# A change to a kernel

A Trainium2 kernel in Tile. Each change is traced through the code before it is run; then its result is given, and at the end why.

## The inputs

From the reference program:

~~~python
D_MODEL = 1024
BATCH = 1
SEQ = 1024
DEPTH = 2
DEC_BATCH = 8
DEC_SEQ = 1
PAST_LEN = 1024
PAGE_SIZE = 128
N_EVEN = (DEPTH + 1) // 2
N_ODD = DEPTH // 2
EPS = 1e-6
CONV_K = 4
ATT_HEADS = 8
ATT_HD = 64
ATT_W = ATT_HEADS * ATT_HD
ROT_DIM = ATT_HD // 4
ROPE_THETA = 500000.0
DILATION_PATTERNS = ((128, 1), (512, 4), (2048, 16))
WIN_MAX = max(w for w, _ in DILATION_PATTERNS)
SSD_HEADDIM = 64
SSD_INNER = D_MODEL
SSD_HEADS = SSD_INNER // SSD_HEADDIM
SSD_GROUPS = 2
SSD_STATE = 128
SSD_CHUNK = 128
SSD_CONV_CH = SSD_INNER + 2 * SSD_GROUPS * SSD_STATE
EVEN_SPLITS = (ATT_W, ATT_W, ATT_W, ATT_W, SSD_INNER, SSD_CONV_CH, SSD_HEADS)
EVEN_IN = sum(EVEN_SPLITS)
EVEN_MIX = ATT_W + SSD_INNER
MLSTM_INNER = 2 * D_MODEL
MLSTM_HEADS = 8
MLSTM_HD = MLSTM_INNER // MLSTM_HEADS
MLSTM_CHUNK = 128
ODD_SPLITS = (MLSTM_INNER, MLSTM_INNER, MLSTM_INNER, MLSTM_INNER, MLSTM_HEADS, MLSTM_HEADS, MLSTM_INNER)
ODD_IN = sum(ODD_SPLITS)
~~~

The reference program's inputs, by name, type and shape:

~~~text
x_prompt: float32 [1, 1024, 1024]
x_sample: float32 [8, 1, 1024]
cache_attn_k: float32 [1, 8, 1024, 8, 64]
cache_attn_v: float32 [1, 8, 1024, 8, 64]
state_ssd_conv: float32 [1, 8, 3, 1536]
state_ssd: float32 [1, 8, 16, 64, 128]
state_mlstm_conv: float32 [1, 8, 3, 4096]
state_mlstm_c: float32 [1, 8, 8, 256, 256]
state_mlstm_n: float32 [1, 8, 8, 256]
state_mlstm_m: float32 [1, 8, 8]
norm_w: float32 [2, 1024]
final_norm_w: float32 [1024]
w_in_even: float32 [1, 1024, 4624]
w_out_even: float32 [1, 1536, 1024]
ssd_conv_w: float32 [1, 4, 1536]
ssd_conv_b: float32 [1, 1536]
ssd_dt_bias: float32 [1, 16]
ssd_a_log: float32 [1, 16]
ssd_d: float32 [1, 16]
ssd_norm_w: float32 [1, 1024]
w_in_odd: float32 [1, 1024, 10256]
w_out_odd: float32 [1, 2048, 1024]
mlstm_conv_w: float32 [1, 4, 4096]
mlstm_conv_b: float32 [1, 4096]
mlstm_igate_b: float32 [1, 8]
mlstm_fgate_b: float32 [1, 8]
mlstm_norm_w: float32 [1, 2048]
~~~

## The kernel

This version passes the check below. Parts that the changes do not touch are left out, as marked.

~~~python
from collections import deque
from contextlib import ExitStack
import concourse.bass as bass
from concourse import mybir
F32 = mybir.dt.float32
F32R = mybir.dt.float32r
AF = mybir.ActivationFunctionType
ALU = mybir.AluOpType
AX = mybir.AxisListType
PSUM = bass.MemoryType.PSUM
DRAM = bass.MemoryType.DRAM
T = 1032
NP = 1024
NS = 8
CH = 344
W1 = 388
SLABS0 = 15
SLABS1 = 15
PS_MM = 3
EPS = 1e-6
PIECES = ((0, 256), (256, 256), (512, 520))
LOG1P = [1.0, 1.0 / 3, 1.0 / 5, 1.0 / 7, 1.0 / 9, 1.0 / 11, 1.0 / 13, 1.0 / 15]
def body(ctx, tc, I, O):
    nc = tc.nc
    V, A, G, PE = nc.vector, nc.scalar, nc.gpsimd, nc.tensor
    mult, add, sub, mx, mn = ALU.mult, ALU.add, ALU.subtract, ALU.max, ALU.min
    load = nc.sync.dma_start
    store = nc.sync.dma_start
    def pool(name, bufs=1, stack=ctx, **kw):
        return stack.enter_context(tc.tile_pool(name=name, bufs=bufs, **kw))
# ... lines 31 to 38 left out
    def scope(tag, slabs):
        st = ctx.enter_context(ExitStack())
        cur["stack"] = st
        cur["cst"] = pool("cst" + tag, 1, st)
        cur["sm"] = pool("sm" + tag, 2, st)
        cur["slab"] = pool("slab" + tag, slabs, st)
        return st
    def S(name, dt=F32):
        return cur["slab"].tile([128, 1040], dt, tag="S", name=name)
    def XS(name, dt=F32R):
        return xpool.tile([128, 1040], dt, tag="X", name=name)
    def EP(name, dt=F32):
        return cur["ep"].tile([128, 1040], dt, tag="E", name=name)
    def SM(name, shape, bufs=2, dt=F32):
        return cur["sm"].tile(shape, dt, tag=name, name=name, bufs=bufs)
    def MM(name="mm"):
        return ps.tile([128, 512], F32, tag="mm", name=name, bufs=PS_MM)
    def X(name="ax"):
        return ps.tile([128, 512], F32, tag="ax", name=name, bufs=8 - PS_MM)
    def TMP(name="tmp"):
        return tmpp.tile([128, 520], F32, tag="tmp", name=name)
    def D(name, shape):
        return dr.tile(shape, F32, name=name)
    def C(name, shape, src=None, p=None):
        t = (p or cur["cst"]).tile(shape, F32, name=name)
        if src is not None:
            load(t, src)
        return t
    def split(hi, lo, src, eng=V):
        A.copy(hi, src)
        eng.tensor_tensor(lo, src, hi.bitcast(F32), sub)
    def wsplit(src, n, th, tl, eng=V):
        raw = rawp.tile([128, 1040], F32, tag="raw", name="raw")
        load(raw[:, :n], src)
        split(th[:, :n], tl[:, :n], raw[:, :n], eng)
        return th, tl
    def mm3(out, terms):
        n = 3 * len(terms)
        i = 0
        for ah, al, bh, bl in terms:
            for l, r in ((ah, bh), (ah, bl), (al, bh)):
                PE.matmul(out, l, r, start=i == 0, stop=i == n - 1)
                i += 1
    class Weights:
        def __init__(self, srcs, engs=(V,)):
            self.engs = deque(engs)
            self.srcs = deque(srcs)
            self.ready = deque()
        def fetch(self):
            if self.srcs:
                src, n = self.srcs.popleft()
                p = cur["w"]
                th = p.tile([128, 1024], F32R, tag="wh", name="wh")
                tl = p.tile([128, 1024], F32R, tag="wl", name="wl")
                self.ready.append(wsplit(src, n, th, tl, self.engs[0]))
                self.engs.rotate(-1)
        def next(self, ahead=1):
            while len(self.ready) <= ahead and self.srcs:
                self.fetch()
            return self.ready.popleft()
    def proj_c(w, xh, xl, c):
        p = MM("pf")
        cs = slice(c * CH, (c + 1) * CH)
        terms = []
        for k in range(8):
            ws = slice(k * 128, (k + 1) * 128)
            terms.append((w[0][:, ws], w[1][:, ws], xh[k][:, cs], xl[k][:, cs]))
        mm3(p[:, :CH], terms)
        return p
    layer0 = scope("0", SLABS0)
    xs0 = [S(f"x{k}") for k in range(8)]
    for k in range(8):
        load(xs0[k][:, 0:256], I["xT"][:, k, 0:256])
    ident = C("ident", [128, 128], I["ident"], gcst)
    normw = C("normw", [128, 2, 8], I["normw"], gcst)
    ones = C("ones", [128, 128], None, gcst)
    G.memset(ones, 1.0)
# ... lines 116 to 120 left out
    def stat_r(acc, n, scale, post):
        p = X("pst")
        r = smg.tile([128, 8], F32, tag="str", name="str")
        cols = [(o, min(128, n - o)) for o in range(0, n, 128)]
        for j, (o, w) in enumerate(cols):
            PE.matmul(p[:w, j : j + 1], acc[:, o : o + w], ones[:, 0:1], start=True, stop=True)
        nb = n // 128
        for m, js in ((128, slice(0, nb)), (n % 128, slice(nb, nb + 1))):
            if m:
                rs = r[:m, js]
                V.tensor_scalar(rs, p[:m, js], scale, EPS, mult, add)
                G.tensor_tensor(rs, rs, mhalf[:m, js], ALU.pow)
                if post != 1.0:
                    V.tensor_scalar(rs, rs, post, None, mult)
        return r
    def r_bcast(r, n):
        out = []
        for c0 in range(0, n, 512):
            p = X("prb")
            for o in range(c0, min(n, c0 + 512), 128):
                w = min(128, n - o)
                dg = smg.tile([128, 128], F32, tag="dg", name="dg")
                V.tensor_scalar(dg[:w, :w], ident[:w, :w], r[:w, o // 128 : o // 128 + 1], None, mult)
                PE.matmul(p[:, o - c0 : o - c0 + w], ones[:w, :], dg[:w, :w], start=True, stop=True)
            out.append((c0, min(512, n - c0), p))
        return out
    def hsum(acc, src, first):
        if first:
            A.activation(acc, src, AF.Square)
        else:
            n = src.shape[-1]
            q = TMP("sq")
            A.activation(q[:, :n], src, AF.Square)
            V.tensor_tensor(acc, acc, q[:, :n], add)
    def scaled(t, src, wcol, pbs):
        for o, w, p in pbs:
            V.scalar_tensor_tensor(t[:, o : o + w], src[:, o : o + w], wcol, p[:, :w], mult, mult)
    def sink(src, wcol, pbs, hi, lo, eng=V, xs=None):
        n = src.shape[-1]
        t = TMP("xnt")
        scaled(t, src, wcol, pbs)
        split(hi, lo, t[:, :n], eng)
        if xs is not None:
            split(xs[:, 0:8], xs[:, 8:16], t[:, 512:520])
    def pairs(tiles):
        return lambda k, c0, w: tiles[k // 2][:, (k % 2) * 520 + c0 : (k % 2) * 520 + c0 + w]
    def gate_c(w, xh, xl, c, dst):
        p = proj_c(w, xh, xl, c)
        th = TMP("gth")
        A.activation(th[:, :CH], p[:, :CH], AF.Tanh, scale=0.5)
        V.scalar_tensor_tensor(dst, th[:, :CH], 1.0, p[:, :CH], add, mult)
    def conv_c(w, xh, xl, c, raw, samp):
        p = proj_c(w, xh, xl, c)
        if c < 2:
            A.copy(raw[:, 3 + c * CH : 3 + (c + 1) * CH], p[:, :CH])
        else:
            A.copy(raw[:, 3 + 2 * CH : 3 + NP], p[:, : CH - 8])
            V.tensor_copy(samp, p[:, CH - 8 : CH])
    def conv_tail(raw, o, w4, b1, tail):
        V.tensor_scalar(o[:, :NP], raw[:, 0:NP], w4[:, 0:1], b1, mult, add)
        for j in range(1, 4):
            V.scalar_tensor_tensor(o[:, :NP], raw[:, j : j + NP], w4[:, j : j + 1], o[:, :NP], mult, add)
        G.tensor_scalar(tail, raw[:, NP : NP + 3], 1.0, None, mult)
        A.activation(raw[:, :NP], o[:, :NP], AF.Tanh)
        V.scalar_tensor_tensor(o[:, :NP], raw[:, :NP], 1.0, o[:, :NP], add, mult)
    def conv_raw():
        raw = S("craw")
        G.memset(raw[:, 0:3], 0.0)
        return raw
    def conv_sample(raws, hist, w, b, n, outconv):
        y = SM("csy", [128, 12, 8], 1)[:, :n]
        t = SM("cst", [128, 12, 8], 1)[:, :n]
        def wb(j):
            return w[:, :, j : j + 1].broadcast_to([128, n, 8])
        V.tensor_tensor(y, hist[:, :, 0, :], wb(0), mult)
        for j in range(1, 4):
            src = hist[:, :, j, :] if j < 3 else raws
            V.tensor_tensor(t, src, wb(j), mult)
            V.tensor_tensor(y, y, t, add)
        V.tensor_tensor(y, y, b.unsqueeze(2).broadcast_to([128, n, 8]), add)
        A.activation(t, y, AF.Tanh)
        V.scalar_tensor_tensor(t, t, 1.0, y, add, mult)
# ... lines 203 to 205 left out
    def softplus_neg(x, n, neg):
# ... lines 207 to 210 left out
        A.activation(e, e, AF.Exp, scale=-1.0)
        V.tensor_scalar(a, e, 2.0, None, add)
        V.reciprocal(a, a)
        V.tensor_tensor(e, e, a, mult)
        V.tensor_tensor(u, e, e, mult)
        V.tensor_scalar(a, u, LOG1P[7], None, mult)
        for c in LOG1P[6:0:-1]:
            V.scalar_tensor_tensor(a, a, c, u, add, mult)
        V.scalar_tensor_tensor(a, a, LOG1P[0], e, add, mult)
        if neg:
            V.tensor_scalar(x, x, 0.0, None, mn)
            V.scalar_tensor_tensor(x, a, -2.0, x, mult, add)
        else:
            V.tensor_scalar(x, x, 0.0, None, mx)
            V.scalar_tensor_tensor(x, a, 2.0, x, mult, add)
    xh = [XS(f"xh{k}") for k in range(8)]
    xl = [XS(f"xl{k}") for k in range(8)]
    w1stack = ctx.enter_context(ExitStack())
    w1p = pool("w1p", 5, w1stack)
    def w1_fetch(g, j):
        th = w1p.tile([128, 2 * W1], F32R, tag="w1h", name="w1h")
        tl = w1p.tile([128, 2 * W1], F32R, tag="w1l", name="w1l")
        return wsplit(I["w1"][g, j], 2 * W1, th, tl)
    w1q = deque((g, j) for g in range(4) for j in range(4))
    w1r = deque(w1_fetch(*w1q.popleft()) for _ in range(2))
    for c0, n in PIECES[1:]:
        for k in range(8):
            load(xs0[k][:, c0 : c0 + n], I["xT"][:, k, c0 : c0 + n])
    for c0, n in PIECES:
        acc = TMP("acc")[:, :n]
        cs = slice(c0, c0 + n)
        for k in range(8):
            hsum(acc, xs0[k][:, cs], k == 0)
        pbs = r_bcast(stat_r(acc, n, 1.0 / 1024, 1.0), n)
        for k in range(8):
            sink(xs0[k][:, cs], normw[:, 0, k : k + 1], pbs, xh[k][:, cs], xl[k][:, cs])
        if c0 == 0:
            w1r.extend(w1_fetch(*w1q.popleft()) for _ in range(2))
    rot_c = C("rot_c", [128, 9, 16], I["rot_c"])
    rot_s = C("rot_s", [128, 9, 16], I["rot_s"])
    amask = S("amask")
    load(amask[:, :1024], I["amask"])
    dtr = C("dtr", [128, 9, 16])
    G.memset(dtr, 0.0)
    scw = C("scw", [128, 12, 4], I["scw"])
    scb = C("scb", [128, 12], I["scb"])
    G.tensor_scalar(scw, scw, 0.5, None, mult)
    G.tensor_scalar(scb, scb, 0.5, None, mult)
    dsk = C("dsk", [128, 8], I["dsk"])
    snw = C("snw", [128, 8], I["snw"])
    qd = D("qd", [8, 512])
    kd = D("kd", [8, 512])
    vd = D("vd", [8, 512])
    ad = D("ad", [4, 128, NP])
    zd = D("zd", [12, 128, T])
    aT = [None] * 4
    qT = [None] * 4
    kT = [None] * 4
    vt = [None] * 4
    side = deque()
    def pump(n=1):
        for _ in range(n):
            if side:
                side.popleft()()
    att_state = {}
    def att_a(g, i, h):
        n = 128 * (i + 1)
        hs = slice(h * 64, h * 64 + 64)
        P = S("P")
        st = SM("ast", [128, 4], 4)
# ... lines 281 to 292 left out
    def att_b(g, i, h):
        n = 128 * (i + 1)
        nb = -(-n // 512)
        hs = slice(h * 64, h * 64 + 64)
        P, st = att_state.pop((g, i, h))
        if h == 0:
            att_state["ao"] = SM("ao", [128, 128])
        ao = att_state["ao"]
        PT = S("PT")
# ... lines 302 to 324 left out
    def att_pump(n, limit):
        for _ in range(n):
            k = att_state.setdefault("pos", 0)
            if k > limit * 16 or k > len(att_seq):
                return
            if k < len(att_seq) and k < limit * 16:
                att_a(*att_seq[k])
            elif k < len(att_seq):
                return
            if k > 0:
                att_b(*att_seq[k - 1])
            att_state["pos"] = k + 1
    def qkv_block(g, b, wp):
        m = 128 if b < 8 else 8
        c0 = b * 128
        p = MM("pq")
        terms = []
        for k in range(8):
            wv = slice((k % 2) * W1, (k % 2) * W1 + W1)
            terms.append((xh[k][:, c0 : c0 + m], xl[k][:, c0 : c0 + m], wp[k // 2][0][:, wv], wp[k // 2][1][:, wv]))
        mm3(p[:m, :W1], terms)
        qk = SM("qk", [128, 4, 64], 3)
        A.copy(qk[:m].rearrange("p a b -> p (a b)"), p[:m, 0:256])
        V.tensor_copy(dtr[:m, b, 4 * g : 4 * g + 4], p[:m, 384:388])
        ra = SM("ra", [128, 4, 16])
        cb = rot_c[:m, b : b + 1, :].broadcast_to([m, 4, 16])
        s1 = rot_s[:m, b : b + 1, 0:8].broadcast_to([m, 4, 8])
        s2 = rot_s[:m, b : b + 1, 8:16].broadcast_to([m, 4, 8])
        G.tensor_tensor(ra[:m, :, 0:8], qk[:m, :, 8:16], s1, mult)
        G.tensor_tensor(ra[:m, :, 8:16], qk[:m, :, 0:8], s2, mult)
        G.tensor_tensor(qk[:m, :, 0:16], qk[:m, :, 0:16], cb, mult)
        G.tensor_tensor(qk[:m, :, 0:16], qk[:m, :, 0:16], ra[:m], add)
        if b < 8:
            V.tensor_copy(vt[g][:, c0 : c0 + 128], p[:, 256:384])
            store(O["ak"][c0 : c0 + 128, g * 128 : g * 128 + 128], qk[:, 2:4, :].rearrange("p a b -> p (a b)"))
            return qk
        gs = slice(g * 128, g * 128 + 128)
        vs = SM("vs", [8, 128])
        A.copy(vs, p[:8, 256:384])
        store(O["aks"][:, gs], qk[:8, 2:4, :].rearrange("p a b -> p (a b)"))
        store(O["avs"][:, gs], vs)
        store(qd[:, gs], qk[:8, 0:2, :].rearrange("p a b -> p (a b)"))
        store(kd[:, gs], qk[:8, 2:4, :].rearrange("p a b -> p (a b)"))
        store(vd[:, gs], vs)
    def qk_T(g, b, qk):
        c0 = b * 128
        pt = X("pqk")
        for j in range(2):
            PE.transpose(pt[:, j * 128 : j * 128 + 128], qk[:, 2 * j : 2 * j + 2, :].rearrange("p a b -> p (a b)"), ident)
        A.activation(qT[g][:, c0 : c0 + 128], pt[:, 0:128], AF.Copy, scale=-0.125)
        V.tensor_copy(kT[g][:, c0 : c0 + 128], pt[:, 128:256])
    for g in range(4):
        while len(w1r) < 4:
            w1r.append(w1_fetch(*w1q.popleft()))
        wp = [w1r.popleft() for _ in range(4)]
        qT[g], kT[g], vt[g] = S("qT"), S("kT"), S("vt")
        prev = None
        for b in range(9):
            qk = qkv_block(g, b, wp)
            if prev is not None:
                qk_T(g, b - 1, prev)
            prev = qk
            if b == 7 and w1q:
                w1r.append(w1_fetch(*w1q.popleft()))
            att_pump(2, g)
        store(
            O["av"].rearrange("(b p) f -> p b f", p=128)[:, :, g * 128 : g * 128 + 128],
            vt[g][:, :1024].rearrange("p (b f) -> p b f", b=8),
        )
    w1stack.close()
    wstack0 = ctx.enter_context(ExitStack())
    cur["w"] = pool("wp0", 2, wstack0)
    cur["ep"] = pool("ep0", 3, wstack0)
    wq0 = Weights([(I["wf"][f], 1024) for f in range(24)])
    dtb = C("dtb", [128, 16], I["dtb"].partition_broadcast(128))
    alog = C("alog", [128, 16], I["alog"].partition_broadcast(128))
    dtf = dtr.rearrange("p a b -> p (a b)")
    dta = C("dta", [128, 9, 16])
    dtaf = dta.rearrange("p a b -> p (a b)")
    acum = C("acum", [128, 128])
    nacum = C("nacum", [128, 128])
    wl = C("wl", [128, 128])
    dec = C("dec", [128, 128])
    acd = D("acd", [128, 128])
    def dt_prep():
        V.tensor_tensor(dtr, dtr, dtb.unsqueeze(1).broadcast_to([128, 9, 16]), add)
        softplus_neg(dtf, 144, False)
        A.activation(alog, alog, AF.Exp)
        V.tensor_scalar(alog, alog, -1.0, None, mult)
        V.tensor_tensor(dta, dtr, alog.unsqueeze(1).broadcast_to([128, 9, 16]), mult)
        pac = X("pac")
        PE.matmul(pac[:, 0:128], tri, dtaf[:, 0:128], start=True, stop=True)
# ... lines 417 to 424 left out
        act_sb = smg.tile([128, 128], F32, tag="dg", name="act_sb")
# ... lines 426 to 435 left out
    def dec_prep():
        for t, src in ((q_b, qd), (k_b, kd), (v_b, vd)):
            for hf in range(2):
                load(t[hf * 64 : hf * 64 + 64], src.rearrange("b (h d) -> (b h) d", d=64))
    def dec_k(j):
        t = S("dk")
        load(t[:, :1024], I["ck"][:, j * 1024 : j * 1024 + 1024])
        tv = t[:, :1024].rearrange("p (a b) -> p a b", b=64)
        G.tensor_tensor(tv, tv, q_b.unsqueeze(1).broadcast_to([128, 16, 64]), mult)
        V.reduce_sum(dsc[:, j * 16 : j * 16 + 16], tv, AX.X)
    def dec_soft():
        t = SM("dnk", [128, 64], 1)
        V.tensor_tensor(t, q_b, k_b, mult)
        V.reduce_sum(dsc[:, 128:129], t, AX.X)
        V.scalar_tensor_tensor(dsc, dsc, 0.125, decm, mult, add)
        V.reduce_max(dao[:, 65:66], dsc, AX.X)
        nm_ = SM("dnm", [128, 1], 1)
        V.tensor_scalar(nm_, dao[:, 65:66], -1.0, None, mult)
        A.activation(dsc, dsc, AF.Exp, bias=nm_, accum_out=dao[:, 64:65])
    def dec_v(j):
        t = S("dv")
        load(t[:, :1024], I["cv"][:, j * 1024 : j * 1024 + 1024])
        tv = t[:, :1024].rearrange("p (a b) -> p a b", b=128)
        G.tensor_tensor(tv, tv, dsc[:, 0:128].unsqueeze(1).broadcast_to([128, 8, 128]), mult)
        V.reduce_sum(dao[:, j * 8 : j * 8 + 8], tv, AX.X)
    def dec_fin():
# ... lines 462 to 473 left out
        store(attd.rearrange("b (h d) -> (b h) d", d=64), o2[:, 0:64])
        o3 = TMP("do3")[:8, :512]
        load(o3, attd)
        att_state["o3"] = o3
    def dec_fin2():
        o3 = att_state["o3"]
        p = X("pda")
        for g in range(4):
            PE.transpose(p[:, g * 8 : g * 8 + 8], o3[:, g * 128 : g * 128 + 128], ident[:8, :8])
        V.tensor_copy(asamp.rearrange("p a b -> p (a b)"), p[:, 0:32])
    dq = deque([dec_prep])
    dq.extend(lambda j=j: dec_k(j) for j in range(8))
    dq.append(dec_soft)
    dq.extend(lambda j=j: dec_v(j) for j in range(8))
    dq.append(dec_fin)
    def dpump(n):
        for _ in range(n):
            if dq:
                dq.popleft()()
    scs = C("scs", [128, 12, 3, 8], I["scs"])
    xbs = C("xbs", [128, 12, 8])
    cvo = C("cvo", [128, 12, 3])
    xbc = []
    for f in range(12):
# ... lines 498 to 500 left out
        for c in range(3):
            conv_c(w, xh, xl, c, raw, xbs[:, f])
            if f < 6:
                att_pump(1, 4)
            if f > 3:
                dpump(1)
        conv_tail(raw, o, scw[:, f], scb[:, f : f + 1], cvo[:, f])
        xbc.append(o)
        if f == 5:
            att_pump(20, 4)
        if f == 7:
            dt_prep()
    xy, bc = xbc[:8], xbc[8:]
    store(O["sconv"], cvo)
    st = C("ssdst", [128, 1040])
    ssd_state = {}
    def ssd_prep(c, g):
        tok = slice(c * 128, c * 128 + 128)
        g0 = c * 16 + g * 8
        E = EP("sE")[:, :1024]
        load(E, acd[g0 : g0 + 8, :].rearrange("h i -> (h i)").partition_broadcast(128))
        Ev = E.rearrange("p (h i) -> p h i", h=8)
        Bt, Ct = bc[g], bc[2 + g]
        Cev = None
        if c > 0:
            Ce = S("sC")
            Cev = Ce[:, :1024].rearrange("p (h i) -> p h i", h=8)
            A.activation(Ce[:, :1024], E, AF.Exp)
            V.tensor_tensor(Cev, Cev, Ct[:, tok].unsqueeze(1).broadcast_to([128, 8, 128]), mult)
        G.affine_select(Ev, Ev, [[0, 8], [1, 128]], ALU.is_ge, -1e30, base=0, channel_multiplier=-1)
        for h in range(8):
            A.activation(Ev[:, h], Ev[:, h], AF.Exp, bias=nacum[:, g0 + h : g0 + h + 1])
        pc = X("pcb")
        PE.matmul(pc[:, 0:128], Bt[:, tok], Ct[:, tok], start=True, stop=True)
        PE.transpose(pc[:, 128:256], Bt[:, tok], ident)
        V.tensor_tensor(Ev, Ev, pc[:, 0:128].unsqueeze(1).broadcast_to([128, 8, 128]), mult)
        bt = SM("sbt", [128, 128])
        A.copy(bt, pc[:, 128:256])
        px = X("pxt")
        for j in range(4):
            PE.transpose(px[:, j * 128 : j * 128 + 128], xy[4 * g + j][:, tok], ident)
        xx = S("sx")
        gi = slice(g0, g0 + 8)
        xd = xx[:, 0:512].rearrange("p (h d) -> p h d", h=8)
        xw = xx[:, 512:1024].rearrange("p (h d) -> p h d", h=8)
        pxv = px.rearrange("p (h d) -> p h d", h=8)
        V.tensor_tensor(xd, pxv, dtf[:, gi].unsqueeze(2).broadcast_to([128, 8, 64]), mult)
        V.tensor_tensor(xw, pxv, wl[:, gi].unsqueeze(2).broadcast_to([128, 8, 64]), mult)
        ssd_state[c, g] = (Ev, Cev, bt, xx, xd)
    def ssd_main(c, g):
        tok = slice(c * 128, c * 128 + 128)
        gi = slice(c * 16 + g * 8, c * 16 + g * 8 + 8)
        Ev, Cev, bt, xx, xd = ssd_state.pop((c, g))
        py = X("py")
        for j in range(4):
            for hh in range(2):
# ... lines 557 to 559 left out
                if c > 0:
                    PE.matmul(o, st[:, g * 512 + h * 64 : g * 512 + h * 64 + 64], Cev[:, h], start=False, stop=True)
        pl = X("psl")
        PE.matmul(pl, bt, xx[:, 512:1024], start=True, stop=True)
# ... lines 564 to 566 left out
        else:
            sv = sg.rearrange("p (h d) -> p h d", h=8)
            V.tensor_tensor(sv, sv, dec[:, gi].unsqueeze(2).broadcast_to([128, 8, 64]), mult)
            V.tensor_tensor(sg, sg, pl, add)
        for j in range(4):
            f = 4 * g + j
            V.scalar_tensor_tensor(xy[f][:, tok], xy[f][:, tok], dsk[:, f : f + 1], py[:, j * 128 : j * 128 + 128], mult, add)
    x_b = C("x_b", [128, 64])
    y_b = C("y_b", [128, 64])
# ... lines 576 to 581 left out
    def dss_prep():
# ... lines 583 to 590 left out
        t2 = smg.tile([128, 128], F32, tag="dg", name="dst2")[:64]
# ... lines 592 to 606 left out
    def dss_step(j):
        t = S("dst")
        load(t[:, :1024], I["sst"][:, j * 1024 : j * 1024 + 1024])
        xd = SM("dxd", [128, 8])
        V.tensor_scalar(xd, x_b[:, j * 8 : j * 8 + 8], dsc2[:, 0:1], None, mult)
        for u in range(2):
            o = TMP("dso")[:, :512]
            ov = o.rearrange("p (a b) -> p a b", b=128)
            tu = t[:, u * 512 : u * 512 + 512]
            tv = tu.rearrange("p (a b) -> p a b", b=128)
            G.tensor_tensor(ov, xd[:, 4 * u : 4 * u + 4].unsqueeze(2).broadcast_to([128, 4, 128]), B_b.unsqueeze(1).broadcast_to([128, 4, 128]), mult)
            V.scalar_tensor_tensor(tu, tu, dsc2[:, 1:2], o, mult, add)
            G.tensor_tensor(ov, tv, C_b.unsqueeze(1).broadcast_to([128, 4, 128]), mult)
            V.reduce_sum(y_b[:, j * 8 + 4 * u : j * 8 + 4 * u + 4], ov, AX.X)
        store(O["ssds"][:, j * 1024 : j * 1024 + 1024], t[:, :1024])
    def dss_fin():
        V.scalar_tensor_tensor(y_b, x_b, dsc2[:, 2:3], y_b, mult, add)
        store(syd.rearrange("b (h d) -> (b h) d", d=64), y_b)
        o3 = rawp.tile([128, 1040], F32, tag="raw", name="so3")[:8, :1024]
        load(o3, syd)
        att_state["o3"] = o3
    def dss_fin2():
        o3 = att_state["o3"]
        p = X("psy")
        for f in range(8):
            PE.transpose(p[:, f * 8 : f * 8 + 8], o3[:, f * 128 : f * 128 + 128], ident[:8, :8])
        for f in range(8):
            V.tensor_copy(xy[f][:, NP:T], p[:, f * 8 : f * 8 + 8])
    dq.append(dss_prep)
    dq.extend(lambda j=j: dss_step(j) for j in range(8))
    dq.insert(len(dq) - 5, dec_fin2)
    dq.extend([dss_fin, lambda: None, lambda: None, dss_fin2])
    h1d = D("h1d", [8, 128, T])
    yop = [([], []), ([], [])]
    aop = [([], []), ([], [])]
    bg = deque()
    def bpump(n):
        for _ in range(n):
            if bg:
                bg.popleft()()
    def mix_y(hv, alloc):
        n = 520 if hv else 512
        c0 = 512 * hv
        box = {}
        zs = deque()
        def zload(f):
            z = TMP("zl")
            load(z[:, :n], zd[f, :, c0 : c0 + n])
            zs.append(z)
        def gate(f):
            y = xy[f][:, c0 : c0 + n]
            if f == 0:
                zload(0)
            if f < 7:
                zload(f + 1)
            V.tensor_tensor(y, y, zs.popleft()[:, :n], mult)
            if f == 0:
                box["acc"] = SM("yac", [128, 520], 1)[:, :n]
            hsum(box["acc"], y, f == 0)
        def stat():
            box["r"] = stat_r(box["acc"], n, 0.25 / 1024, 0.5)
        def bcast():
            box["p"] = r_bcast(box["r"], n)
        def out(k):
            if k % 2 == 0:
                for u in range(2):
                    yop[hv][u].append(alloc(k // 2, u))
            hi, lo = (pairs(yop[hv][u])(k, 0, n) for u in range(2))
            sink(xy[k][:, c0 : c0 + n], snw[:, k : k + 1], box["p"], hi, lo)
        bg.extend(lambda f=f: gate(f) for f in range(8))
        bg.extend([stat, bcast])
        bg.extend(lambda k=k: out(k) for k in range(8))
    def mix_att(hv, src):
        n = 520 if hv else 512
        for p in range(2):
            for u in range(2):
                aop[hv][u].append(XS("ao"))
            r, hi, lo = (t.rearrange("p (j t) -> p j t", j=2)[:, :, :n] for t in (src(p), aop[hv][0][p], aop[hv][1][p]))
            split(hi, lo, r)
    def out_f(wq, nk, ops, hv, res, dst):
        n = 520 if hv else 512
        r = rawp.tile([128, 1040], F32, tag="raw", name="res")
# ... lines 689 to 692 left out
        for i in range(nk):
            w, o = wq(i)
            for c0, m, p in pieces:
                ah, al = (ops[hv][u](i, c0, m) for u in range(2))
                ws = slice(o, o + 128)
                for q, (wt, at) in enumerate(((w[0], ah), (w[0], al), (w[1], ah))):
                    PE.matmul(p[:, :m], wt[:, ws], at, start=i == 0 and q == 0, stop=i == nk - 1 and q == 2)
        for c0, m, p in pieces:
            V.tensor_tensor(dst[:, c0 : c0 + m], p[:, :m], r[:, c0 : c0 + m], add)
        return dst[:, :n]
    def wstream(wts):
        st_ = {"n": 0}
        def get(i):
            if st_["n"] % 8 == 0:
                st_["w"] = wts.next()
            o = (st_["n"] % 8) * 128
            st_["n"] += 1
            return st_["w"], o
        return get
    sq = deque((c, g) for c in range(8) for g in range(2))
    pend = deque()
    def ssd_pump(n=1):
        for _ in range(n):
            if sq:
                k = sq.popleft()
                ssd_prep(*k)
                pend.append(k)
            if len(pend) > 1 or (pend and not sq):
                ssd_main(*pend.popleft())
    wqo = Weights([(I["wo0"][j], 1024) for _ in range(2) for j in range(12)])
    gA = []
    ssd_pump(1)
    for f in range(12):
        w = wq0.next()
        if f == 8:
            ssd_pump(20)
            while pend:
                ssd_main(*pend.popleft())
            store(O["ssd"], st[:, :1024])
            mix_y(0, lambda k, u: S("mh", F32R) if u == 0 or k == 0 else EP("ml", F32R))
        if f == 11:
            wqo.fetch()
        for c in range(3):
            t = TMP("gz")
            c0 = c * CH
            if f >= 8:
                a = TMP("al")
                n = min(CH, NP - c0)
                load(a[:, :n], ad[f - 8, :, c0 : c0 + n])
                if c == 2:
                    G.tensor_scalar(a[:, n:CH], asamp[:, f - 8], 1.0, None, mult)
            gate_c(w, xh, xl, c, t[:, :CH])
            if f < 8:
                store(zd[f][:, c0 : c0 + CH], t[:, :CH])
                if c < 2 or f < 2:
                    ssd_pump(1)
                dpump(1)
                continue
            if f % 2 == 0 and c == 0:
                gA.append(S("gA"))
            if c < 2:
                o = (f % 2) * 520 + c0
                n = min(CH, 512 - c0)
                V.scalar_tensor_tensor(gA[-1][:, o : o + n], t[:, :n], 0.5, a[:, :n], mult, mult)
            if c > 0:
                n = max(512 - c0, 0)
                V.scalar_tensor_tensor(t[:, n:CH], t[:, n:CH], 0.5, a[:, n:CH], mult, mult)
                store(zd[f][:, c0 + n : c0 + CH], t[:, n:CH])
            bpump(2)
    bpump(40)
    mix_att(0, lambda p: gA[p])
    def operand(hv, u):
        def f(i, c0, w):
            if i < 8:
                return pairs(yop[hv][u])(i, c0, w)
            return pairs(aop[hv][u])(i - 8, c0, w)
        return f
    xsm = gcst.tile([128, 8, 16], F32R, name="xsm")
    hacc = st
    xh1, xl1 = [], []
    def xn1_piece(hv, src):
        n = 520 if hv else 512
        c0 = 512 * hv
        box = {}
        def stat():
            box["r"] = stat_r(hacc[:, hv * 520 : hv * 520 + n], n, 1.0 / 1024, 1.0)
        def bcast():
            box["p"] = r_bcast(box["r"], n)
        def out(k):
            if hv == 0:
                xh1.append(XS(f"yh{k}"))
                xl1.append(XS(f"yl{k}"))
            hi, lo = (t[k][:, c0 : c0 + n] for t in (xh1, xl1))
            sink(src(k)[:, :n], normw[:, 1, k : k + 1], box["p"], hi, lo, G if hv and k % 2 else V, xsm[:, k] if hv else None)
        bg.extend([stat, bcast])
        bg.extend(lambda k=k: out(k) for k in range(8))
    def h1_reload(k):
        t = rawp.tile([128, 1040], F32, tag="raw", name="h1r")
        load(t[:, :512], h1d[k][:, 0:512])
        return t
    def attB(p):
        r = rawp.tile([128, 1040], F32, tag="raw", name="atB")
        load(r.rearrange("p (j t) -> p j t", j=2), zd[8 + 2 * p : 10 + 2 * p, :, 512:T].rearrange("j p t -> p j t"))
        return r
    h1 = None
    ops = [[operand(hv, u) for u in range(2)] for hv in range(2)]
    wst = wstream(wqo)
    for hv in range(2):
        n = 520 if hv else 512
        c0 = 512 * hv
        if hv:
            h1 = [S("h1") for _ in range(4)]
        for f in range(8):
            dst = pairs(h1)(f, 0, n) if hv else None
            dst = out_f(wst, 12, ops, hv, I["xT"][:, f, c0 : c0 + n], dst)
            store(h1d[f][:, c0 : c0 + n], dst)
            hsum(hacc[:, hv * 520 : hv * 520 + n], dst, f == 0)
            if hv == 0:
                dpump(4)
                if f == 0:
                    dpump(40)
                    mix_y(1, lambda k, u: S("mh", F32R))
                if f < 7:
                    bpump(3)
                if f == 5:
                    mix_att(1, attB)
            elif f == 1:
                xn1_piece(0, h1_reload)
            if hv and f > 1:
                bpump(2)
    xn1_piece(1, lambda k: pairs(h1)(k, 0, 520))
    bpump(40)
    xh, xl = xh1, xl1
    wstack0.close()
    layer0.close()
    layer1 = scope("1", SLABS1)
    cur["w"] = pool("wp1", 2, layer1)
    wq1 = Weights([(I[n_][h, j], 1024) for h in range(8) for n_, cnt in (("wq", 4), ("wz", 2)) for j in range(cnt)])
    gb = C("gb", [128, 16], I["gb"].partition_broadcast(128))
    wgr = C("wgr", [128, 8, 16], I["wg"])
    wgs = cur["cst"].tile([128, 8, 32], F32R, name="wgs")
    split(wgs[:, :, 0:16], wgs[:, :, 16:32], wgr)
    mnw = C("mnw", [128, 16], I["mnw"])
    G.tensor_scalar(mnw, mnw, 0.5, None, mult)
    mcw = C("mcw", [128, 32, 4], I["mcw"])
    mcb = C("mcb", [128, 32], I["mcb"])
    G.tensor_scalar(mcw, mcw, 0.5, None, mult)
    G.tensor_scalar(mcb, mcb, 0.5, None, mult)
# ... lines 841 to 858 left out
    def gates_c(c):
        p = MM("pg")
        cs = slice(c * CH, (c + 1) * CH)
        for k in range(8):
            PE.matmul(p[:32, :CH], wgs[:, k], xh[k][:, cs], start=k == 0, stop=False)
            PE.matmul(p[:32, :CH], wgs[:, k], xl[k][:, cs], start=False, stop=k == 7)
        A.copy(g32[:32, cs], p[:32, :CH])
    def gates():
        pgt = X("pgt")
        for b in range(8):
            PE.transpose(pgt[:, b * 32 : b * 32 + 32], g32[:32, b * 128 : b * 128 + 128], ident[:32, :32])
        PE.transpose(pgt[:8, 256:288], g32[:32, NP:T], ident[:32, :32])
        for m, bs, cs in ((128, slice(0, 8), slice(0, 256)), (8, slice(8, 9), slice(256, 288))):
            pv = pgt[:m, cs].rearrange("p (b q) -> p b q", q=32)
            nb = bs.stop - bs.start
            for t, o in ((ig, 0), (lf, 8)):
                V.tensor_copy(t[:m, bs], pv[:, :, o : o + 8])
                V.tensor_tensor(t[:m, bs], t[:m, bs], pv[:, :, 16 + o : 24 + o], add)
                V.tensor_tensor(t[:m, bs], t[:m, bs], gb[:m, o : o + 8].unsqueeze(1).broadcast_to([m, nb, 8]), add)
        softplus_neg(lff, 72, True)
        for g in range(4):
# ... lines 880 to 937 left out
    def head_norm(x, d, m, half):
        V.reciprocal(d[:, 1:2], d[:, 0:1])
        if half != 1.0:
            V.tensor_scalar(d[:, 1:2], d[:, 1:2], half, None, mult)
        bs = SM("mbs", [128, 8], 3)[:m]
        V.bn_stats(bs[:, 0:6], x)
        V.bn_aggr(bs[:, 6:8], bs[:, 0:6])
        V.tensor_scalar(d[:, 2:3], bs[:, 7:8], d[:, 1:2], d[:, 1:2], mult, mult)
        G.tensor_scalar(d[:, 2:3], d[:, 2:3], EPS, None, add)
        G.tensor_tensor(d[:, 2:3], d[:, 2:3], mhalf[:m, 0:1], ALU.pow)
        G.tensor_tensor(d[:, 2:3], d[:, 2:3], d[:, 1:2], mult)
        V.tensor_scalar(x, x, bs[:, 6:7], d[:, 2:3], sub, mult)
    def ml_prep(hd, c):
        h = hd["h"]
        tok = slice(c * 128, c * 128 + 128)
        ix = c * 8 + h
        E = SM("mE", [128, 128], 3)
# ... lines 955 to 976 left out
        tok = slice(c * 128, c * 128 + 128)
# ... lines 978 to 1000 left out
    def ml_out(hd, c):
        h = hd["h"]
        tok = slice(c * 128, c * 128 + 128)
        x = hd["x", c]
        pH = X("mH")
        for j in range(2):
            PE.transpose(pH[:, j * 128 : j * 128 + 128], x[:, j * 128 : j * 128 + 128], ident)
        hT = SM("mhT", [128, 2, 128])
        for j in range(2):
            V.scalar_tensor_tensor(hT[:, j], pH[:, j * 128 : j * 128 + 128], mnw[:, 2 * h + j : 2 * h + j + 1], hd["z"][j][:, tok], mult, mult)
        store(hTd[2 * h : 2 * h + 2, :, tok].rearrange("j p t -> p j t"), hT)
    def dml_group(g):
# ... lines 1013 to 1049 left out
        def step(j):
# ... lines 1051 to 1053 left out
            for e in range(4):
                es = slice(e * 256, e * 256 + 256)
                dd = j * 4 + e
                V.scalar_tensor_tensor(t[:, es], vb[:, 0:256], kw[:, dd : dd + 1], t[:, es], mult, add)
# ... lines 1058 to 1062 left out
        def fin():
# ... lines 1064 to 1075 left out
            for h2 in range(2):
                for j in range(2):
                    t_ = 2 * (2 * g + h2) + j
                    pv = ph[:, j * 16 : j * 16 + 16].rearrange("p (b h) -> p h b", h=2)[:, h2]
                    V.scalar_tensor_tensor(hss[:, t_], pv, mnw[:, t_ : t_ + 1], szs[:, t_], mult, mult)
        side.extend(lambda j=j: step(j) for j in range(8))
        side.extend([lambda: None, lambda: None, fin])
    wvp = deque((h, j) for h in range(8) for j in range(4))
    wvr = deque()
    def wv_fetch(n):
        for _ in range(n):
            h, j = wvp.popleft()
            wvr.append(wsplit(I["wvo"][h, j], 1024, S("wvh", F32R), S("wvl", F32R), G))
    def vo_block(hd, c, wv):
        p = MM("pvo")
        g, h2 = divmod(hd["h"], 2)
        if c < 8:
            terms = []
            for k in range(8):
                o = (k % 2) * 512
                terms.append((xh[k][:, c * 128 : c * 128 + 128], xl[k][:, c * 128 : c * 128 + 128], wv[k // 2][0][:, o : o + 512], wv[k // 2][1][:, o : o + 512]))
            mm3(p, terms)
            vv = SM("mvv", [128, 257])
# ... lines 1099 to 1103 left out
        else:
            for k in range(8):
                o = (k % 2) * 512
                for u in range(2):
                    PE.matmul(p[:16], xsm[:, k], wv[k // 2][u][:, o : o + 512], start=k == 0 and u == 0, stop=k == 7 and u == 1)
            vo8 = TMP("vo8")[:, :512]
            A.copy(vo8[:16], p[:16])
            for u in range(2):
                for j in range(2):
                    store(svo[u, j, g, :, h2], vo8[u * 8 : u * 8 + 8, j * 256 : j * 256 + 256])
    def mstage(hd, c):
        if c < 8:
            ml_prep(hd, c)
        if 1 <= c <= 8:
            ml_main(hd, c - 1)
        if 2 <= c <= 9:
            ml_out(hd, c - 2)
    def head_end(hd):
        h = hd["h"]
        for j in range(2):
            store(O["mc"][h, j * 128 : j * 128 + 128], hd["C"][:, j, 0:256])
        V.tensor_scalar(nout[:, 2 * h : 2 * h + 2], hd["C"][:, :, 256], 0.5, None, mult)
    tail = deque()
    for h in range(8):
        g, h2 = divmod(h, 2)
        hd = {"h": h}
        qk = []
        for jj in range(2):
            raws = [conv_raw(), conv_raw()]
            if h == 0 and jj == 0:
                wts = [wq1.next(1), wq1.next(0)]
                for c in range(3):
                    for u in range(2):
                        conv_c(wts[u], xh, xl, c, raws[u], mxs[:, u])
                    gates_c(c)
                gates()
            for u in range(2):
                j = 2 * jj + u
                t_ = 4 * h + j
                if h or jj:
                    w = wq1.next()
                    for c in range(3):
                        conv_c(w, xh, xl, c, raws[u], mxs[:, j])
                    if tail:
                        tail.popleft()()
                o = S("cout")
                conv_tail(raws[u], o, mcw[:, t_], mcb[:, t_ : t_ + 1], mcv[:, t_])
                qk.append(o)
            pump(2)
        while tail:
            tail.popleft()()
        hd["q"], hd["k"] = qk[0:2], qk[2:4]
        wv_fetch(2)
# ... lines 1157 to 1160 left out
        for j in range(2):
            w = wq1.next()
            t2 = S("msz")
            for c in range(3):
                gate_c(w, xh, xl, c, t2[:, c * CH : (c + 1) * CH])
            V.tensor_copy(szs[:, 2 * h + j], t2[:, NP:T])
            hd["z"].append(t2)
            wv_fetch(1)
            pump()
        wv = [wvr.popleft() for _ in range(4)]
        hd["C"] = SM("Cst", [128, 2, 257])
        for c in range(9):
            vo_block(hd, c, wv)
            if c == 1:
                p = X("pms")
                PE.transpose(p[:32, 0:128], t.rearrange("p a b -> p (a b)"), ident)
                t2 = SM("mst2", [32, 128], 1)
                V.tensor_copy(t2, p[:32, 0:128])
                for j in range(4):
                    store(sqk[j // 2, g, :, h2, (j % 2) * 128 : (j % 2) * 128 + 128], t2[j * 8 : j * 8 + 8])
            mstage(hd, c)
            pump()
        tail.append(lambda hd=hd: mstage(hd, 9))
        tail.append(lambda hd=hd: head_end(hd))
        if h2 == 1:
            tail.append(lambda g=g: dml_group(g))
    wqf = Weights([(I["wo1"][f][:, o * 1024 : o * 1024 + 1024], 1024) for _ in range(2) for f in range(8) for o in range(2)], (G,))
    def hT_half(hv, mh, ml, ks):
        n = 520 if hv else 512
        for k in ks:
            al = S if hv and k < 3 else XS
            mh.append(al("oh", F32R))
            ml.append(al("ol", F32R))
            r = rawp.tile([128, 1040], F32, tag="raw", name="hld")
            rv, hi, lo = (t.rearrange("p (j t) -> p j t", j=2) for t in (r, mh[k], ml[k]))
            load(rv[:, :, :512], hTd[2 * k : 2 * k + 2, :, 512 * hv : 512 * hv + 512].rearrange("j p t -> p j t"))
            if hv:
                G.tensor_scalar(rv[:, :, 512:520], hss[:, 2 * k : 2 * k + 2], 1.0, None, mult)
            split(hi[:, :, :n], lo[:, :, :n], rv[:, :, :n])
    mixA, mixB = ([], []), ([], [])
    wqf.fetch()
    hT_half(0, *mixA, range(1))
    wqf.fetch()
    hT_half(0, *mixA, range(1, 7))
    while tail:
        tail.popleft()()
    hT_half(0, *mixA, range(7, 8))
    store(O["mn"], nout)
    store(O["mconv"], mcv)
    yacc = S("yacc")
    box = {}
    def fin_norm(hv):
        n = 520 if hv else 512
        c0 = 512 * hv
        y2 = box[hv]
        def stat():
            box["r"] = stat_r(yacc[:, hv * 520 : hv * 520 + n], n, 1.0 / 1024, 1.0)
        def bcast():
            box["p"] = r_bcast(box["r"], n)
        def one(k):
            t = TMP("fin")
            scaled(t, pairs(y2)(k, 0, n), fnw[:, k : k + 1], box["p"])
            store(O["yT"][:, k, c0 : c0 + n], t[:, :n])
        bg.extend([stat, bcast])
        bg.extend(lambda k=k: one(k) for k in range(8))
    ops = [[pairs(m) for m in mixA], [pairs(m) for m in mixB]]
    wst = wstream(wqf)
    for hv in range(2):
        n = 520 if hv else 512
        c0 = 512 * hv
        y2 = box[hv] = [S("y2") for _ in range(4)]
        for f in range(8):
            dst = out_f(wst, 16, ops, hv, h1d[f][:, c0 : c0 + n], pairs(y2)(f, 0, n))
            hsum(yacc[:, hv * 520 : hv * 520 + n], dst, f == 0)
            pump(2)
            bpump(2)
            if hv == 0 and f == 6:
                pump(40)
                hT_half(1, *mixB, range(3))
            if hv == 0 and f == 7:
                wqf.fetch()
                hT_half(1, *mixB, range(3, 5))
                wqf.fetch()
                hT_half(1, *mixB, range(5, 8))
        fin_norm(hv)
    bpump(40)
def host_inputs(inp):
    import numpy as np
# ... lines 1249 to 1252 left out
    def cols(v, n):
        return c(v.reshape(n, 128).T)
    x = np.concatenate([g["x_prompt"][0], g["x_sample"][:, 0]], 0)
    d["xT"] = c(x.T.reshape(8, 128, T).transpose(1, 0, 2))
    d["normw"] = c(g["norm_w"].reshape(2, 8, 128).transpose(2, 0, 1))
    d["fnw"] = cols(g["final_norm_w"], 8)
    we = g["w_in_even"][0]
    w1 = []
    for p in range(4):
        s = slice(p * 128, p * 128 + 128)
        w1.append(np.concatenate([we[:, 0:512][:, s], we[:, 512:1024][:, s], we[:, 1024:1536][:, s], we[:, 4608 + 4 * p : 4612 + 4 * p]], 1))
    w1 = np.stack(w1)
    d["w1"] = c(w1.reshape(4, 4, 2, 128, W1).transpose(0, 1, 3, 2, 4).reshape(4, 4, 128, 2 * W1))
    def ftiles(w):
        k, n = w.shape
        return w.reshape(k // 128, 128, n // 128, 128).transpose(2, 1, 0, 3).reshape(n // 128, 128, k)
# ... lines 1269 to 1278 left out
    d["ddp"] = c(np.tile(dd, 8).reshape(128, 1))
# ... lines 1280 to 1289 left out
    def count(dist):
        return ((dist >= 0) & (dist <= 128)).astype(int) + ((dist >= 0) & (dist <= 512) & (dist % 4 == 0)) + ((dist >= 0) & (dist <= 2048) & (dist % 16 == 0))
    def lnc(dist):
        n = count(dist)
        return np.where(n > 0, np.log(np.maximum(n, 1)), -1e30).astype(f32)
# ... lines 1295 to 1310 left out
    for h in range(8):
        e = slice(h * 256, h * 256 + 256)
        q, k, v, o = (wi[:, j * 2048 : (j + 1) * 2048][:, e] for j in range(4))
        wq.append(ftiles(np.concatenate([q, k], 1)))
        wz.append(ftiles(wi[:, 8208:10256][:, e]))
        wvo.append(np.concatenate([v, o], 1).reshape(4, 2, 128, 512).transpose(0, 2, 1, 3).reshape(4, 128, 1024))
    d["wq"], d["wz"], d["wvo"] = c(np.stack(wq)), c(np.stack(wz)), c(np.stack(wvo))
    d["wg"] = c(wi[:, 8192:8208].reshape(8, 128, 16).transpose(1, 0, 2))
    d["gb"] = c(np.concatenate([g["mlstm_igate_b"][0], g["mlstm_fgate_b"][0]]))
    d["wo1"] = c(ftiles(g["w_out_odd"][0]))
# ... lines 1321 to 1334 left out
OUTS = {
# ... lines 1336 to 1382 left out
def kernel(**inputs):
# ... lines 1384 to 1389 left out
    feed, I, O = {}, {}, {}
    for n, a in arrays.items():
        feed["in_" + n] = a
        I[n] = nc.dram_tensor("in_" + n, a.shape, F32, kind="ExternalInput").ap()
    for n, shape in OUTS.items():
        O[n] = nc.dram_tensor("out_" + n, shape, F32, kind="ExternalOutput").ap()
# ... lines 1396 to 1400 left out
~~~

## The check

Each version is built for the chip and then run in the instruction-level simulator with its race detector on. The run must end, and the outputs must be finite and agree with the reference within bounds. A version can fail by a data race, a semaphore race, a deadlock, NaN or inf, wrong values, a read of memory that it has not written, or a refusal by the build. The simulator fills memory that was never written with NaN and refuses most reads of bytes that still belong to an earlier tile. Tile gives a tile its slot at its first write; tiles of one tag take their slots in the order in which the code first writes them, while other ready work may be reordered; a deadlock over slots is found when the kernel is built.

## Change 1, to the kernel above

~~~diff
--- before.py
+++ after.py
@@ -232,20 +232,37 @@
         tl = w1p.tile([128, 2 * W1], F32R, tag="w1l", name="w1l")
         return wsplit(I["w1"][g, j], 2 * W1, th, tl)
     w1q = deque((g, j) for g in range(4) for j in range(4))
-    w1r = deque(w1_fetch(*w1q.popleft()) for _ in range(2))
+    w1r = deque()
+    bg = deque()
+    def bpump(n):
+        for _ in range(n):
+            if bg:
+                bg.popleft()()
+    def xn0_piece(c0, n):
+        cs = slice(c0, c0 + n)
+        box = {}
+        def square(k):
+            if k == 0:
+                box["acc"] = TMP("acc")[:, :n]
+            hsum(box["acc"], xs0[k][:, cs], k == 0)
+        def stat():
+            box["r"] = stat_r(box["acc"], n, 1.0 / 1024, 1.0)
+        def bcast():
+            box["p"] = r_bcast(box["r"], n)
+        def out(k):
+            sink(xs0[k][:, cs], normw[:, 0, k : k + 1], box["p"], xh[k][:, cs], xl[k][:, cs])
+        bg.extend(lambda k=k: square(k) for k in range(8))
+        bg.extend([stat, bcast])
+        bg.extend(lambda k=k: out(k) for k in range(8))
+    for c0, n in PIECES:
+        xn0_piece(c0, n)
+    bpump(8)
+    for _ in range(4):
+        w1r.append(w1_fetch(*w1q.popleft()))
     for c0, n in PIECES[1:]:
         for k in range(8):
             load(xs0[k][:, c0 : c0 + n], I["xT"][:, k, c0 : c0 + n])
-    for c0, n in PIECES:
-        acc = TMP("acc")[:, :n]
-        cs = slice(c0, c0 + n)
-        for k in range(8):
-            hsum(acc, xs0[k][:, cs], k == 0)
-        pbs = r_bcast(stat_r(acc, n, 1.0 / 1024, 1.0), n)
-        for k in range(8):
-            sink(xs0[k][:, cs], normw[:, 0, k : k + 1], pbs, xh[k][:, cs], xl[k][:, cs])
-        if c0 == 0:
-            w1r.extend(w1_fetch(*w1q.popleft()) for _ in range(2))
+    bpump(10)
     rot_c = C("rot_c", [128, 9, 16], I["rot_c"])
     rot_s = C("rot_s", [128, 9, 16], I["rot_s"])
     amask = S("amask")
@@ -387,6 +404,8 @@
             if b == 7 and w1q:
                 w1r.append(w1_fetch(*w1q.popleft()))
             att_pump(2, g)
+            if g == 0 and b < 4:
+                bpump(9)
         store(
             O["av"].rearrange("(b p) f -> p b f", p=128)[:, :, g * 128 : g * 128 + 128],
             vt[g][:, :1024].rearrange("p (b f) -> p b f", b=8),
@@ -526,7 +545,7 @@
             Ce = S("sC")
             Cev = Ce[:, :1024].rearrange("p (h i) -> p h i", h=8)
             A.activation(Ce[:, :1024], E, AF.Exp)
-            V.tensor_tensor(Cev, Cev, Ct[:, tok].unsqueeze(1).broadcast_to([128, 8, 128]), mult)
+            G.tensor_tensor(Cev, Cev, Ct[:, tok].unsqueeze(1).broadcast_to([128, 8, 128]), mult)
         G.affine_select(Ev, Ev, [[0, 8], [1, 128]], ALU.is_ge, -1e30, base=0, channel_multiplier=-1)
         for h in range(8):
             A.activation(Ev[:, h], Ev[:, h], AF.Exp, bias=nacum[:, g0 + h : g0 + h + 1])
@@ -634,16 +653,10 @@
             V.tensor_copy(xy[f][:, NP:T], p[:, f * 8 : f * 8 + 8])
     dq.append(dss_prep)
     dq.extend(lambda j=j: dss_step(j) for j in range(8))
-    dq.insert(len(dq) - 5, dec_fin2)
     dq.extend([dss_fin, lambda: None, lambda: None, dss_fin2])
     h1d = D("h1d", [8, 128, T])
     yop = [([], []), ([], [])]
     aop = [([], []), ([], [])]
-    bg = deque()
-    def bpump(n):
-        for _ in range(n):
-            if bg:
-                bg.popleft()()
     def mix_y(hv, alloc):
         n = 520 if hv else 512
         c0 = 512 * hv
@@ -724,6 +737,8 @@
     ssd_pump(1)
     for f in range(12):
         w = wq0.next()
+        if f == 1:
+            dec_fin2()
         if f == 8:
             ssd_pump(20)
             while pend:
@@ -746,7 +761,6 @@
                 store(zd[f][:, c0 : c0 + CH], t[:, :CH])
                 if c < 2 or f < 2:
                     ssd_pump(1)
-                dpump(1)
                 continue
             if f % 2 == 0 and c == 0:
                 gA.append(S("gA"))
@@ -759,6 +773,7 @@
                 V.scalar_tensor_tensor(t[:, n:CH], t[:, n:CH], 0.5, a[:, n:CH], mult, mult)
                 store(zd[f][:, c0 + n : c0 + CH], t[:, n:CH])
             bpump(2)
+            dpump(1)
     bpump(40)
     mix_att(0, lambda p: gA[p])
     def operand(hv, u):
@@ -808,12 +823,12 @@
             store(h1d[f][:, c0 : c0 + n], dst)
             hsum(hacc[:, hv * 520 : hv * 520 + n], dst, f == 0)
             if hv == 0:
-                dpump(4)
-                if f == 0:
+                dpump(3)
+                if f == 1:
                     dpump(40)
                     mix_y(1, lambda k, u: S("mh", F32R))
                 if f < 7:
-                    bpump(3)
+                    bpump(4)
                 if f == 5:
                     mix_att(1, attB)
             elif f == 1:
@@ -1184,7 +1199,7 @@
         tail.append(lambda hd=hd: head_end(hd))
         if h2 == 1:
             tail.append(lambda g=g: dml_group(g))
-    wqf = Weights([(I["wo1"][f][:, o * 1024 : o * 1024 + 1024], 1024) for _ in range(2) for f in range(8) for o in range(2)], (G,))
+    wqf = Weights([(I["wo1"][f][:, o * 1024 : o * 1024 + 1024], 1024) for _ in range(2) for f in range(8) for o in range(2)], (V, G))
     def hT_half(hv, mh, ml, ks):
         n = 520 if hv else 512
         for k in ks:
~~~

### Trace

1. Hunks in order.
 - Prologue: `bg`/`bpump` move up. The norm of layer 0 becomes closures (tags tmp, str, dg, ax; tiles `xs0`, `xh`, `xl`), and four `w1_fetch` calls come before the loads of pieces 1 and 2.
 - qkv loop: `bpump(9)` for g=0, b<4.
 - `ssd_prep`: the `Cev` multiply moves from V to G.
 - `dq`: `dec_fin2` leaves the queue, and the later `bg` definition goes.
 - Gate loop: `dec_fin2()` at f==1; `dpump(1)` moves from f<8 to f>=8 (tags S, tmp, raw, ax).
 - Output loop: `dpump(3)`, `mix_y(1)` at f==1, `bpump(4)`.
 - `wqf`: engines (V, G).

2. Does each qkv block find its columns of `xh`/`xl` written? Each piece gives 8 squares + stat + bcast + 8 outs = 18 closures, 54 in all. `bpump(8)` runs the piece 0 squares, which read `xs0[k][:, 0:256]`, loaded near the top. `bpump(10)` runs its stat, bcast and outs, so columns 0..255 exist for b=0 and b=1. After b=0: piece 1 squares and stat. After b=1: its bcast and outs, columns 256..511, before b=2. After b=2: piece 2 squares and stat. After b=3: its bcast and outs, columns 512..1031, before b=4. The total 8+10+36 = 54 leaves `bg` empty for `mix_y`. placeholder Every column has its writer first.

3. Can a closure see the wrong piece? `cs`, `n` and `box` are locals of each `xn0_piece` call, and k is bound by default. `acc` is taken at k==0 and read last in stat, inside the same pump of 9 for pieces 1 and 2. For piece 0 wsplits and the loads into `xs0` lie between, and they take no tmp tile. `r` crosses one qkv block, which takes no str tile. The `prb` banks (two for n=520) are taken and consumed in one pump, so `pqk` cannot be caught behind them. The bindings hold.

4. Slabs in the prologue: `xs0` 8 + `amask` 1 + qT/kT/vt 3 = 12 of 15. `att_pump(2, 0)` returns at k=0, because `k < limit * 16` is false, so no P or PT appears. `xs0` ends after b=3. The w1 tags hold 4 entries, then 5 at b==7, against 5 slots. Both fit.

5. `G.tensor_tensor(Cev, Cev, Ct...)`: `Ce` and `bc` are slabs in SBUF. The Trainium skill's PSUM page bars GpSimd from PSUM only, and there is no PSUM operand here. The predecessor, an ACT Exp, and the consumer, a matmul, are ordered by Tile's tracked dependencies. The (V, G) split works on `raw` and weight tiles, again SBUF, and `rotate` only alternates engines.

6. Is `o3` set when `dec_fin2()` runs at f==1? dq holds 1+8+1+8+1 = 19 entries, and the xbc loop pumps 8×3 = 24, so `dec_fin` ran at f=10. `dss_fin`, which overwrites `att_state["o3"]`, is now pumped only at f=11. `asamp` is written at f=1 and read at f>=8. The order holds.

7. dq now has dss_prep, 8 steps, dss_fin, two blanks and dss_fin2 = 13. The gate loop gives 4×3 = 12 pumps: f8 prep, s0, s1; f9 s2, s3, s4; f10 s5, s6, s7; f11 fin, blank, blank. dss_fin2 runs in `dpump(3)` at output f=0. It writes `xy[f][:, NP:T]` before `mix_y(1)` is queued at f=1. `mix_y(0)` touches only columns 0..511. The values agree in order; what dss_prep reads is left out.

8. Is there a slab for every "dst"? bpump items: f9 c2 out0-1, f10 c0 out2-3, c1 out4-5, c2 out6-7. S tiles of `mix_y(0)`: 2, then 1, 1, 1 = 5. `gA`: one at f8, one at f10. At f10 c1: xy 8 + gA 2 + mh 4 = 14, so s6 takes the 15th. At f10 c2 the fifth mh takes it when s6's store ends: 15 held. s7's "dst" is the sixteenth demand.

9. Who releases one for s7? xy waits for `mix_y(1)`, and mh waits for the hv=0 matmuls. `gA` is released by `mix_att(0)`, after the loop. For `gA[0]` that needs f8 and f9 gate work plus X slots, which `xh`/`xl` free after the last projection. None of these read "dst" 7, and the next S tile in code order comes later. Other ready work may pass the stalled load, so the slab tag alone makes no cycle.

10. Does s7 hold something f11 needs? Its two `TMP("dso")` are first written by `G.tensor_tensor(ov, xd...)`, which does not need t. Both are held until t arrives. f11 then needs al, gth and gz together: 3 + 2 = 5 tmp slots. The passing code shows a need of at least 3 (al + gth + gz). The bufs of `tmpp` is in the omitted lines 31 to 38. With 5 the f11 gate work can run before t arrives; with 4 it waits, but the f11 projections take no tmp slot. The printed lines do not decide it. The f11 weights are already fetched by `wq0.next`, and `wqo.fetch()` precedes so3 in tag raw.

11. so3 holds a raw slot past the first `out_f`. Its release needs only the transposes into `psy`, which do not depend on that `out_f`'s sum. No cycle follows there.

12. `mix_y(1)`: 18 items at 4 per f from f=1 end at f=5, before `mix_att(1, attB)`. mh for hv=1: 8+5+2 = 15, then each pair of outs frees two xy slabs. Queue and slots close.

13. The weighing: every moved read has its writer in front, and the new G operands are legal. The riskiest new access is the s7 "dst" load with all 15 slabs full. It is closed by `mix_att(0, lambda p: gA[p])`, which frees `gA[0]` without s7. The forecast is a pass; a slot deadlock in the build is the main alternative.

Verdict before the run: it passes the check (chance of passing: 64 in 100).

### Result

The version passed the check.

## Why change 1 passed

A near version read memory that it had not written, or went out of bounds:

~~~text
RuntimeError: Attempt to read data for sbuf tensor asamp_3203 (id: 424) accessed memory that's uninitialized
~~~

From that version to this one:

~~~diff
--- before.py
+++ after.py
@@ -654,5 +654,4 @@
     dq.append(dss_prep)
     dq.extend(lambda j=j: dss_step(j) for j in range(8))
-    dq.insert(len(dq) - 5, dec_fin2)
     dq.extend([dss_fin, lambda: None, lambda: None, dss_fin2])
     h1d = D("h1d", [8, 128, T])
@@ -739,4 +738,6 @@
     for f in range(12):
         w = wq0.next()
+        if f == 1:
+            dec_fin2()
         if f == 8:
             ssd_pump(20)
~~~

The version holds because every moved piece of work still has its producer ahead of its reader. The tightest place is `asamp`. The gate loop reads it from f=8, c=2 in `G.tensor_scalar(a[:, n:CH], asamp[:, f - 8], 1.0, None, mult)`. The change moves `dpump(1)` from the f<8 trips to the f>=8 trips.

The near version kept `dq.insert(len(dq) - 5, dec_fin2)`. The 24 pumps of the xbc loop had emptied the 19-entry queue, so nine entries stood there and `dec_fin2` landed fifth: `dss_prep`, steps 0 to 2, then `dec_fin2`. With one pump per c from f=8, the fifth falls at f=9, c=1. The f=8, c=2 read was already traced, which gives the message that `asamp` is uninitialized.

`if f == 1: dec_fin2()` puts the write at f=1, seven trips of f ahead of the first read at f=8. `dec_fin` has set `o3` by then, and `dss_fin` replaces it only at f=11. In the kernel before the change, the fifth pump fell at f=1, c=1. The deciding rule is that Tile orders a read only after writes already traced; it follows from the code and the message.

On a chip. No chip run of this version is shown, and a pass in the simulator leaves that open.

The trace in hindsight. The forecast was right. Step 6 decided it: `dec_fin` at f=10 of the xbc loop, the `asamp` write at f=1, the read at f>=8. It did not work out where the old insert would have fallen, but it named the line and the order that matter.

The recount gives 54 closures, 13 queue entries, 15 slabs held when the load of step 7 wants one, and 18 items of `mix_y(1)` done by f=5.

Step 10 rested on the left-out bufs of `tmpp`. The pass settles that no slot cycle arises there, without printing the count. Step 7 left the reads of `dss_prep` open; the pass shows no unwritten read in it.

To carry over. When pumps of a deferred-work queue move to later trips, count the pump on which each queued writer runs and compare it with the trip of its first reader, which may stand outside the queue.
